# A change to a kernel

A Trainium2 kernel in raw Bass. Each change is traced through the code before it is run; then its result is given, and at the end why.

## The inputs

From the reference program:

~~~python
D_MODEL = 2048
BATCH = 1
SEQ = 256
DEPTH = 2
CTX_LEN = 256
GRID_W = 64
D_MIX = D_MODEL
D_CONV = D_MIX // 2
D_RET = D_MIX - D_CONV
RET_HEADS = 8
RET_HEAD_DIM = D_RET // RET_HEADS
CONV_WIDTH = 3
CHUNK = 128
D_IN = 4 * D_CONV + 4 * D_RET
ROPE_BASE = 10000.0
RET_DECAY_OFFSET = 5.0
EPS = 1e-6
DEPTH_2 = 1
HEAD_DIM = 128
MIX_WIDTH = D_MODEL
N_HEADS_TOTAL = MIX_WIDTH // HEAD_DIM
N_HEADS_SB = N_HEADS_TOTAL // 2
N_HEADS_DIL = N_HEADS_TOTAL - N_HEADS_SB
SB_WIDTH = N_HEADS_SB * HEAD_DIM
DIL_WIDTH = N_HEADS_DIL * HEAD_DIM
IN_WIDTH = 3 * (SB_WIDTH + DIL_WIDTH)
IN_SPLITS = (SB_WIDTH, 2 * SB_WIDTH, 3 * SB_WIDTH, 3 * SB_WIDTH + DIL_WIDTH, 3 * SB_WIDTH + 2 * DIL_WIDTH)
D_FF = -(-8 * D_MODEL // (3 * 256)) * 256
PLI_DIM = 256
BLOCK = 128
DIL_GROUPS = ((128, 1), (512, 4), (2048, 16))
NUM_BUCKETS = 32
MAX_DISTANCE = 2048
RMS_EPS = 1e-6
_first_inputs = second_inputs
_narrow_inputs = second_inputs
_drawn_inputs = setup_inputs
def setup_inputs(seed=0):
    out = dict(first_inputs(seed))
    for name, value in second_inputs(seed + 1).items():
        if name != "x":
            out[name + "_2"] = value
    return out
def setup_inputs(seed=0):
    import zlib
    import numpy as np
    out = dict(_drawn_inputs(seed))
    spreads = {}
    factors = {}
    for name, (base, spread) in spreads.items():
        noise = np.random.default_rng([zlib.crc32(name.encode()), seed]).standard_normal(out[name].shape)
        drawn = base * np.exp(spread * noise) if base else spread * noise
        out[name] = jnp.asarray(drawn.astype(out[name].dtype))
    for name, factor in factors.items():
        out[name] = (out[name] * factor).astype(out[name].dtype)
    return out
~~~

## The kernel

This version passes the check below. Parts that the changes do not touch are left out, as marked.

~~~python
import numpy as np
import concourse.bass as bass
import concourse.mybir as mybir
from contextlib import ExitStack, contextmanager
P = 128
D = 2048
KT = D // P
TOK = 256
HALF = 1024
HEADS = 8
FF = 5632
FKT = FF // P
EPS = 1e-6
SLOTS = 4
LEAD = 3
SIDE_SLOTS = 2
SIDE_CHUNKS = 16
PHASES = [
    ("mod0", 8, 8, 1024), ("in0_conv", 7, 8, 1024), ("in0_ret", 8, 8, 1024),
    ("out0", 4, 8, 1024), ("in1_conv", 8, 8, 1024),
    ("in1_ret", 8, 8, 1024), ("out1", 4, 8, 1024), ("sb", 8, 8, 768), ("dil", 8, 8, 768),
    ("out2", 4, 8, 1024), ("ffn_up", 22, 8, 1024), ("ffn_down", 4, 22, 1024),
    ("proj", 1, 4, 1024), ("gate", 4, 8, 1024),
]
BASE, SHAPE = {}, {}
# ... lines 26 to 43 left out
LINKS = {'pool_ret': 1, 'act_in0_conv': 7, 'act_in0_ret': 7, 'act_out0': 4, 'act_in1_conv': 0, 'act_in1_ret': 0, 'act_sb': 8, 'act_dil': 8, 'act_ffn_up': 0, 'act_gate': 0, 'dve_mod0': 0, 'dve_in0_conv': 11, 'dve_in0_ret': 14, 'dve_out0': 0, 'dve_mod1': 0, 'dve_in1_conv': 6, 'dve_in1_ret': 6, 'dve_sb': 8, 'dve_dil': 10, 'dve_ffn_up': 0, 'dve_gate': 2, 'pe_mod0': 0, 'pe_in0_conv': 0, 'pe_in0_ret': 0, 'pe_out0': 0, 'pe_mod1': 0, 'pe_in1_conv': 0, 'pe_in1_ret': 0, 'pe_sb': 0, 'pe_dil': 0, 'pe_ffn_up': 0, 'pe_gate': 0}
# ... lines 45 to 62 stand in the diff
    pos = np.arange(TOK)
# ... lines 64 to 68 left out
    rows = lambda a: np.concatenate([a, a], 1).reshape(2, P, 256).transpose(1, 0, 2).reshape(P, 512)
# ... lines 70 to 84 left out
    onehot = (np.arange(32)[:, None] == bucket[None, :]) & (dist >= 0)[None, :]
    times = (dist <= 128).astype(int) + (dist % 4 == 0) + (dist % 16 == 0)
    times = np.where(dist >= 0, times, 0)
    add = np.where(times > 0, np.log(np.maximum(times, 1)), -1e30)
# ... lines 89 to 96 left out
    def link(self, ins):
        self.n += 1
        ins.then_inc(self.sem, 1)
        self.eng.wait_ge(self.sem, self.at + self.total + self.n)
# ... lines 101 to 108 left out
def over_chunks(eng, chain, key, chunks, paired, body, lag=1):
# ... lines 110 to 132 left out
def build(nc, a, out):
    F32, F32R = mybir.dt.float32, mybir.dt.float32r
    ALU, ACT, AX = mybir.AluOpType, mybir.ActivationFunctionType, mybir.AxisListType
# ... lines 136 to 142 stand in the diff
        raw = sb(top, "raw", [P, SLOTS, 1024])
# ... lines 144 to 147 left out
        ssq = sb(top, "ssq", [P, 4, 4])
        rstd = sb(top, "rstd", [P, 4])
        rstd_root = sb(top, "rstd_root", [P, 4])
# ... lines 151 to 156 stand in the diff
        a_raw = sb(first, "a_raw", [P, 2, 1024])
# ... lines 158 to 160 left out
        gates = sb(layer, "gates", [P, 2, D])
# ... lines 162 to 172 left out
        u = sb(layer, "u", [P, 4, 512])
# ... lines 174 to 185 stand in the diff
        mv = sb(layer, "mv", [P, 4, 2])
# ... lines 187 to 221 stand in the diff
        ffn.close()
        pli = ExitStack()
# ... lines 224 to 235 left out
        main = [top.enter_context(nc.psum_tensor(f"main{i}", [P, 512], F32)) for i in range(4)]
        aux = [top.enter_context(nc.psum_tensor(f"aux{i}", [P, 512], F32)) for i in range(4)]
# ... lines 238 to 245 left out
        eaten = sem("eaten")
        a_in = [sem(f"a_in{i}") for i in range(2)]
        x_cols = [sem(f"x_cols{i}") for i in range(4)]
        free_a, free_d = sem("free_a"), sem("free_d")
        for n in ("side_col half_a half_d side_used side_sum side_T loads_c loads_p act_chain dve_chain pool_chain "
                  "consts lgx lgd cx cz csplit a_hi_split a_lo_split a_eaten sq_done sq_used x_scaled md_c md_T md_d mg_s mg_d mg_w mg_in mg1_in norm_sum norm_root norm_rstd xs_a xs_d tmp_a tmp_d "
                  "wide_in xT_ready h_hi_ready h_ready cv_y cv_q cv_done cf_s cf_q cf_r y_scaled "
# ... lines 253 to 259 stand in the diff
        amat = lambda n: maskd[:, 768 + ATTN_MATS.index(n) * P:768 + (ATTN_MATS.index(n) + 1) * P]
        wd = lambda n: wide[:, WIDE.index(n) * 512:(WIDE.index(n) + 1) * 512]
        wd3 = lambda n: wd(n).rearrange("p (b q) -> p b q", b=2)
        col = lambda n, j=0: cols[:, ds(COLS[n] + j, 1)]
        colv = lambda n, w: cols[:, COLS[n]:COLS[n] + w]
        x3 = X[:, :].rearrange("p (t d) -> p t d", t=4)
        rr = X[:, 2 * D:4 * D].rearrange("p (t d) -> p t d", t=2)
        y_of = [X[:, :].rearrange("p (k n) -> p k n", n=512),
                X[:, 2 * D:4 * D].rearrange("p (k n) -> p k n", n=256)]
        tokens = [4, 2]
        by_act = {"in0_conv", "in0_ret", "in1_conv", "in1_ret", "sb", "dil", "out2", "ffn_down", "gate"}
        done_a, done_d, na, nd = {}, {}, 1, 1
        for name, c, per, w in PHASES:
            done_a[name], done_d[name] = na, nd
            evacuated = {"mod0": 0, "in0_conv": 8, "proj": 0}.get(name, c)
            nd += evacuated
# ... lines 276 to 281 stand in the diff
                return BASE[name] + c * SHAPE[name][1]
            return BASE[name] + (c + 1) * SHAPE[name][1]
# ... lines 284 to 286 left out
        def conv_psum(L, par, i):
# ... lines 288 to 295 stand in the diff
            return act_hi[:, 0:D]
        def prep_index(n):
            return {1: 2, 3: 3, 5: 4, 7: 5}[n]
        def norm_groups(k):
            return {0: (0, 1), 2: (2,), 4: (3,)}.get(k, ())
        def norm_bank(T, kg, kk):
            if T == 4:
                return aux[kk], 0
            return aux[2 * (kg % 2) + kk // 2], 256 * (kk % 2)
# ... lines 305 to 318 left out
        def head_steps(front, back, name, e, par, k):
            front(name, e, par, k)
            if isinstance(e, int) and e == 0:
                if name == "dil":
                    back("sb", 7, 1, k)
# ... lines 324 to 331 stand in the diff
                    head_steps(front, back, "dil", 7, 1, j)
                elif what[0] == "b":
                    back("dil", 7, 1, j)
                else:
                    split(j)
# ... lines 337 to 398 left out
        def _(pool):
# ... lines 400 to 405 left out
            for L in range(2):
# ... lines 407 to 419 left out
                with pool.Fori(0, 8) as e, ch.turn("pool_conv", e, 8):
                    pool.wait_ge(s["cv_y"], 8 * L + e + 1)
                    ch.link(nc.gpsimd.tensor_tensor(out=squares(W), in0=kT[:, 0:W], in1=kT[:, 0:W], op=ALU.mult))
                    nc.gpsimd.tensor_tensor(out=acc[:, 0:W], in0=acc[:, 0:W], in1=squares(W), op=ALU.add).then_inc(s["cv_q"], 1)
                    pool.wait_ge(s["cv_q"], 9 * L + e + 2)
# ... lines 425 to 431 stand in the diff
                    ch.link(nc.gpsimd.tensor_tensor(out=dflat[:, 512:1024], in0=dflat[:, 512:1024], in1=wd("dscale"), op=ALU.mult))
                    pool.wait_ge(s["rt_ec"], 8 * L + e + 1)
                    nc.gpsimd.tensor_tensor(out=dflat[:, 0:512], in0=dflat[:, 0:512], in1=dtmp[:], op=ALU.add).then_inc(s["rt_D"], 1)
                    pool.wait_ge(s["rt_D"], 8 * L + e + 1)
                if L == 0:
# ... lines 437 to 441 left out
                    pool.wait_ge(s["p_lo_ready"], 8)
                    pool.wait_ge(s["p_hi_ready"], 8)
                    pool.dma_start(x3[:, 0:2, :], a["x"].rearrange("(t p) d -> p t d", p=P)).then_inc(s["x_in"], 16)
                    pool.dma_start(x3[:, 2:4, :], a["ctx"].rearrange("(t p) d -> p t d", p=P)).then_inc(s["x_in"], 16)
# ... lines 446 to 462 stand in the diff
            pool.dma_start(ptok[:], a["pT"]).then_inc(s["pt_in"], 16)
        @block.scalar
        def _(act):
# ... lines 466 to 469 left out
            def split(p, slot):
                if isinstance(p, int) and p >= PIECES:
                    return
                act.wait_ge(raw_in[slot], 16 * ((p - slot) // SLOTS) + 16 if isinstance(p, int) else 4 * (p - slot) + 16)
                if not (isinstance(p, int) and p < SLOTS):
                    act.wait_ge(eaten, p - SLOTS + 1)
                A(w_hi[:, slot, :], raw[:, slot, :], ACT.Copy).then_inc(hi_split, 1)
# ... lines 477 to 524 left out
            def sqrt_table():
                ch.link(A(table[:], col("eps"), ACT.Sqrt))
            def norm_root(n, T, scale=1.0 / D):
                act.wait_ge(s["norm_sum"], n + 1)
                A(rstd_root[:, 0:T], rstd[:, 0:T], ACT.Sqrt, bias=col("eps"), scale=scale).then_inc(s["norm_root"], 1)
# ... lines 530 to 535 left out
            def norm_step(n, L, A_cols, B_cols, kg):
# ... lines 537 to 552 left out
# ... lines 553 to 558 stand in the diff
                    m = 4 * prep_index(n) + kg
                    act.wait_ge(s["xT_ready"], m - 7)
# ... lines 561 to 570 left out
                    act.sem_inc(s["pre_sq"], 1)
                if k == 6:
                    norm_root(n, 2)
            def conv(L, e, par, k):
                W = tokens[L] * P
                if k == 0:
# ... lines 577 to 583 stand in the diff
            def ret(L, e, k):
                T = tokens[L]
                if k == 0:
                    act.wait_ge(s["rt_y"], 8 * L + e + 1)
# ... lines 588 to 600 left out
                if k == 2:
                    act.wait_ge(s["rt_T"], 8 * L + e + 1)
                    A(qT[:, 0:T * P], aux[0][:, 0:T * P], ACT.Copy).then_inc(s["rt_qa"], 1)
                if k == 6:
                    act.wait_ge(s["rt_v"], 8 * L + e + 1)
                    A(root[:, 0:T], mv[:, 0:T, 1], ACT.Sqrt, bias=col("eps")).then_inc(s["rt_sq"], 1)
# ... lines 607 to 613 stand in the diff
                A(dflat[:, 0:512], wd("dctxf"), ACT.Exp, scale=lg[:, ds(h, 1)])
# ... lines 615 to 626 left out
            def split_step(n, hi, src, W, k):
                A(hi[:, 2 * k * W:2 * (k + 1) * W], src(k), ACT.Copy).then_inc(s["p_hi_ready"], 1)
            def out_layer(L, e, k):
                T = tokens[L]
                if k == 1:
                    for t in range(T):
                        act.wait_ge(s["out_x"], 16 * L + T * e + t + 1)
                        pause()
# ... lines 635 to 640 stand in the diff
                    act.wait_ge(s["norm_rstd"], 4)
                    if not (isinstance(n, int) and n == 0):
                        act.wait_ge(s["a_y"], n)
# ... lines 644 to 659 left out
                    act.sem_inc(s["d_p"], 1)
# ... lines 661 to 673 left out
            def plain_out(name, e, par, k):
                if k == 0:
                    act.wait_ge(free_a, done_a[name] + e)
                    act.wait_ge(eaten, chunk_end(name, e))
                    for t in range(2):
                        pause()
                        ins = A(xs2[:, t, :], main[2 * par + t][:, :], ACT.Square, accum_out=ssq[:, t, ds(e, 1)])
                    ins.then_inc(free_a, 1)
            def ffn_up(e, par, k):
                if k == 0:
                    act.wait_ge(s["f_g"], e + 1)
                    A(fs, fs, ACT.Silu).then_inc(s["f_s"], 1)
# ... lines 686 to 761 left out
            for L in range(2):
# ... lines 763 to 771 left out
                def ret_start(k):
                    conv(L, 7, 1, k)
                    if k == 7:
# ... lines 775 to 795 stand in the diff
            phase("ffn_up", lambda k: prepare(5, ln("ffnpre"), k), ffn_up)
# ... lines 797 to 824 left out
        def _(dve):
            ch = Chain(dve, s["dve_chain"])
            V = nc.vector
            def split(p, slot):
                if isinstance(p, int) and p >= PIECES:
                    return
                dve.wait_ge(hi_split, p + 1)
                V.tensor_tensor(out=w_lo[:, slot, :], in0=raw[:, slot, :], in1=w_hi[:, slot, :].bitcast(F32), op=ALU.subtract).then_inc(lo_split, 1)
# ... lines 833 to 893 left out
            def norm_sum(n, T, to):
                V.tensor_reduce(out=rstd[:, 0:T], in_=ssq[:, 0:T, :], axis=AX.X, op=ALU.add).then_inc(s["norm_sum"], 1)
                dve.wait_ge(s["norm_root"], n + 1)
                V.reciprocal(out=to[:, 0:T], in_=rstd_root[:, 0:T]).then_inc(s["norm_rstd"], 1)
                dve.wait_ge(s["norm_rstd"], n + 1)
# ... lines 899 to 917 left out
                V.tensor_tensor(out=act_lo[:, cs], in0=u[:].rearrange("p t n -> p (t n)"), in1=act_hi[:, cs].bitcast(F32), op=ALU.subtract).then_inc(s["h_ready"], 1)
                dve.wait_ge(s["h_ready"], m + 1)
            def norm_step(n, T, tmp, hi, lo, A_cols, B_cols, kg):
# ... lines 921 to 936 left out
                ins.then_inc(s["h_ready"], 1)
# ... lines 938 to 943 stand in the diff
# ... lines 944 to 966 left out
                if k == 4:
                    low(3)
                if k == 6:
                    dve.wait_ge(s["pre_sq"], prep_index(n) - 2)
                    norm_sum(n, 2, scale_h)
            def conv(L, e, par, k):
                T = tokens[L]
                S2, W = T // 2, T * P
# ... lines 975 to 988 left out
                if k == 4:
                    dve.wait_ge(s["half_d"], bank_by_bank[f"in{L}_conv"][1] + e + 1)
                    V.tensor_tensor(out=kT[:, 0:W], in0=kT[:, 0:W], in1=u[:, 1, 0:W], op=ALU.mult).then_inc(s["cv_y"], 1)
# ... lines 992 to 998 stand in the diff
                V.reciprocal(out=msb[:, 0:tokens[L] * P], in_=dtmp[:, 0:tokens[L] * P]).then_inc(s["cf_r"], 1)
            def ret(L, e, k):
# ... lines 1001 to 1021 left out
                    V.tensor_tensor(out=qk[:], in0=qk[:], in1=rot, op=ALU.add).then_inc(s["rt_rope"], 1)
# ... lines 1023 to 1046 left out
                if k == 6:
# ... lines 1048 to 1050 left out
                    for t in range(T):
                        ins = V.tensor_scalar(out=kT[:, t * P:(t + 1) * P], in0=aux[1][:, t * P:(t + 1) * P], scalar1=mv[:, t, 0:1],
# ... lines 1053 to 1059 stand in the diff
                                    scalar2=None, op0=ALU.mult).then_inc(s["rt_y"], 1)
                    dve.wait_ge(s["rt_y"], n + 2)
            def split_step(n, hi, lo, src, W, k):
                dve.wait_ge(s["p_hi_ready"], 8 * n + k + 1)
                V.tensor_tensor(out=lo[:, 2 * k * W:2 * (k + 1) * W], in0=src(k), in1=hi[:, 2 * k * W:2 * (k + 1) * W].bitcast(F32), op=ALU.subtract).then_inc(s["p_lo_ready"], 1)
# ... lines 1065 to 1112 left out
                        V.tensor_reduce(out=rmax[:, 1:2], in_=t1[:, 256:384], axis=AX.X, op=ALU.max, negate=True).then_inc(s["d_L"], 1)
# ... lines 1114 to 1137 left out
                    V.tensor_scalar(out=y_of[1][:, ds(n, 1), :].rearrange("p a n -> p (a n)"), in0=aux[0][:, 0:256], scalar1=col("head", n), scalar2=None,
                                    op0=ALU.mult).then_inc(s["a_y"], 1)
                    dve.wait_ge(s["a_y"], n + 2)
            def plain_out(name, row, e, par, k):
                if k == 0:
                    dve.wait_ge(free_a, done_a[name] + e + 1)
                    cs = ds(e * 512, 512)
                    for t in range(2):
                        ins = V.tensor_tensor(out=rr[:, t, cs], in0=main[2 * par + t][:, :], in1=row[:, cs], op=ALU.mult)
                    ins.then_inc(free_d, 1)
# ... lines 1148 to 1157 left out
                    V.tensor_tensor(out=blocks(fs), in0=blocks(main[2 * par][:, :]), in1=inv, op=ALU.mult).then_inc(s["f_g"], 1)
# ... lines 1159 to 1162 left out
                    V.tensor_tensor(out=ff, in0=ff, in1=fs, op=ALU.mult).then_inc(s["f_p"], 1)
# ... lines 1164 to 1166 left out
                    V.tensor_tensor(out=f_lo[:, sl], in0=ff, in1=f_hi[:, sl].bitcast(F32), op=ALU.subtract).then_inc(s["f_lo"], 1)
# ... lines 1168 to 1176 left out
                    V.tensor_copy(out=inv_row[:], in_=aux[0][:, 0:256]).then_inc(s["inv_in"], 1)
# ... lines 1178 to 1186 left out
                        V.tensor_tensor(out=xt, in0=xt, in1=sig[:, t, :], op=ALU.add).then_inc(s["gt_x"], 1)
# ... lines 1188 to 1263 left out
            for p in (LAST + 1, LAST + 2):
                split(p, p % SLOTS)
# ... lines 1266 to 1271 stand in the diff
                phase("in1_conv", lambda k: [layer_step(1, a_layer, b_layer, kg) for kg in norm_groups(k)], lambda e, par, k: conv(1, e, par, k))
            norm = 0
            for L in range(2):
# ... lines 1275 to 1280 left out
                def ret_start(k):
                    conv(L, 7, 1, k)
                    if k == 7:
# ... lines 1284 to 1318 stand in the diff
            dve.wait_ge(free_d, done_d["ffn_up"])
# ... lines 1320 to 1334 left out
        def _(pe):
# ... lines 1336 to 1338 left out
            def piece(name, c, cs, k, parts, tw):
                chunks, per, w = SHAPE[name]
                slot = (BASE[name] + (c if isinstance(c, int) else cs) * per + k) % SLOTS
                n = w // 2
# ... lines 1343 to 1351 stand in the diff
                for t, (bank, c0, c1, stat) in enumerate(parts):
# ... lines 1353 to 1412 left out
            def rows(hi, lo, T, blocks):
                def make(t):
                    return lambda kt: tuple(x[:, kt * T * P + t * P:kt * T * P + (t + 1) * P] for x in (hi, lo))
                return [(bank, c0, c1, make(t)) for t, bank, c0, c1 in blocks]
# ... lines 1417 to 1430 left out
            def stay_warm(bank, n):
                for _ in range(n):
                    mm(bank[:, 0:P], mat("ident"), mat("ones"), start=True, stop=True)
            def norm_T(n, T, xs, kg):
                m = 4 * prep_index(n) + kg
                if T == 4:
                    pe.wait_ge(s["xs_a"], m - 7)
                    pe.wait_ge(s["xs_d"], m - 7)
                    pe.wait_ge(s["tmp_a"], m)
                    pe.wait_ge(s["tmp_d"], m)
                else:
                    pe.wait_ge(s["x_grp"], m - 11)
                    pe.wait_ge(s["h_ready"], m - 1 if kg > 0 else m)
                for kk in range(4):
                    bank, c0 = norm_bank(T, kg, kk)
                    for t in range(T):
                        src = xs[t][:, kk * P:(kk + 1) * P] if T == 4 else x3[:, t, (4 * kg + kk) * P:(4 * kg + kk + 1) * P]
                        ins = tr(bank[:, c0 + t * P:c0 + (t + 1) * P], src)
                ins.then_inc(s["xT_ready"], 1)
            def norm_head(n, T, xs, before, warm):
                def step(k):
                    for kg in norm_groups(k):
                        if kg == 0:
                            if T == 2:
                                pe.wait_ge(free_a, done_a[before] - (1 if before in ("ffn_up", "gate") else 0))
                                pe.wait_ge(free_d, done_d[before] - 1)
                            stay_warm(main[0] if T == 2 else aux[3], warm[0])
                        norm_T(n, T, xs, kg)
                    if k == 0:
                        if T == 4:
                            pe.wait_ge(free_d, done_d[before])
                        stay_warm(main[0], warm[1])
                    if k % 2 == 0:
                        pe.wait_ge(s["h_ready"], 4 * prep_index(n) + k // 2 + 1)
                return step
# ... lines 1466 to 1594 left out
            for L in range(2):
# ... lines 1596 to 1611 left out
                out_parts = (lambda par: rows(act_hi, act_lo, 4, [(t, main[t], 0, 512) for t in range(4)])) if L == 0 else \
                    (lambda par: rows(act_hi, act_lo, 2, [(t, main[2 * par + t], 0, 512) for t in range(2)]))
                def ret_last(j):
# ... lines 1615 to 1649 stand in the diff
                if k == 7:
                    pe.wait_ge(s["inv_d"], 1)
# ... lines 1652 to 1690 left out
def kernel(**inputs):
# ... lines 1692 to 1707 left out
    for L in range(2):
# ... lines 1709 to 1712 left out
    for L in range(2):
# ... lines 1714 to 1722 left out
    column = lambda v: v.reshape(-1, P).T
    vec = []
    for name in COLS:
        L = int(name[-1]) if name[-1] in "01" else 0
        vec.append({
# ... lines 1728 to 1734 stand in the diff
# ... lines 1735 to 1753 left out
~~~

## The check

Each version is built for the chip and then run in the instruction-level simulator with its race detector on. The run must end, and the outputs must be finite and agree with the reference within bounds. A version can fail by a data race, a semaphore race, a deadlock, NaN or inf, wrong values, a read of memory that it has not written, or a refusal by the build. The simulator fills memory that was never written with NaN and refuses most reads of bytes that still belong to an earlier tile.

## Change 1, to the kernel above

~~~diff
--- before.py
+++ after.py
@@ -45,18 +45,17 @@
 COLS, _n = {}, 0
 for _name, _w in [("norm0", 16), ("norm1", 16), ("bmod0", 32), ("bside", 64), ("convw0", 24),
                   ("convw1", 24), ("convn0", 8), ("convn1", 8), ("retn0", 8), ("retn1", 8),
-                  ("mixpre", 16), ("head", 16), ("ffnpre", 16), ("pli", 16), ("eps", 1)]:
+                  ("fin", 16), ("mixpre", 16), ("head", 16), ("ffnpre", 16), ("pli", 16), ("eps", 1)]:
     COLS[_name] = _n
     _n += _w
 NCOLS = _n
 MATS = ["ident", "ones"]
-ATTN_MATS = ["later", "flip"]
+ATTN_MATS = ["later"]
 WIDE = ["cos", "sin", "dpos", "dneg", "dscale", "dctxf", "dctxb"]
 def shape_constants():
     i = np.arange(P)
     mats = {
         "ident": np.eye(P), "later": i[:, None] > i[None, :], "ones": np.ones((P, P)),
-        "flip": i[:, None] + i[None, :] == P - 1,
     }
     f = 32
     inv = (np.float32(10000.0) ** (-np.arange(f, dtype=np.float32) / np.float32(f))).astype(np.float32)
@@ -136,7 +135,7 @@
     ds = bass.ds
     top = ExitStack()
     sb = lambda scope, n, shape, dt=F32: scope.enter_context(nc.sbuf_tensor(n, shape, dt))
-    scratch = nc.dram_tensor("bias_by_distance", [HEADS, 384], F32, kind="Internal").ap()
+    scratch = nc.dram_tensor("bias_by_distance", [HEADS, P, 384], F32, kind="Internal").ap()
     gate_rows = nc.dram_tensor("gate_rows", [3, KT, P], F32, kind="Internal").ap()
     with top:
         X = sb(top, "X", [P, 4 * D])
@@ -151,6 +150,9 @@
         table = sb(top, "table", [P, 1])
         scale_h = sb(top, "scale_h", [P, 4])
         layer = ExitStack()
+        mix_a = sb(top, "mix_a", [P, KT])
+        ssq_fin = sb(top, "ssq_fin", [P, 2, 4])
+        sum_fin = sb(top, "sum_fin", [P, 2])
         act_hi = sb(layer, "act_hi", [P, KT * 512], F32R)
         act_lo = sb(layer, "act_lo", [P, KT * 512], F32R)
         first = ExitStack()
@@ -174,12 +176,13 @@
         qk = sb(layer, "qk", [P, 2, 256])
         qT = sb(layer, "qT", [P, 512])
         kT = sb(layer, "kT", [P, 512])
-        sT = sb(layer, "sT", [P, 4, 256])
+        scores = sb(layer, "scores", [P, 2560])
+        sT = scores[:, 0:1024].rearrange("p (b q) -> p b q", b=4)
+        zr = scores[:, 1024:1536].rearrange("p (t n) -> p t n", t=4)
+        decay = scores[:, 1536:2560].rearrange("p (b q) -> p b q", b=4)
         rot = sT[:, 2:4, :]
         sTc = qk
-        g = sT[:, :, :].rearrange("p b q -> p (b q)")[:, 0:516].rearrange("p (b n) -> p b n", b=2)
-        zr = sb(layer, "zr", [P, 4, 128])
-        decay = sb(layer, "decay", [P, 4, 256])
+        g = scores[:, 0:1024][:, 0:516].rearrange("p (b n) -> p b n", b=2)
         dtmp = sb(layer, "dtmp", [P, 512])
         acc = decay[:, 0:2, :].rearrange("p b q -> p (b q)")
         stats = sb(layer, "stats", [P, 4, 6])
@@ -187,35 +190,38 @@
         root = sb(layer, "root", [P, 4])
         msb = sb(layer, "msb", [P, 512])
         layer.close()
-        block2 = ExitStack()
-        h_hi = sb(block2, "h_hi", [P, KT * 256], F32R)
-        h_lo = sb(block2, "h_lo", [P, KT * 256], F32R)
-        xs2 = sb(block2, "xs2", [P, 2, 512])
-        inv_row = sb(block2, "inv_row", [P, 256])
+        bias = scores[:, 0:2048].rearrange("p (h n) -> p h n", h=HEADS)
         attn = ExitStack()
+        quarters = sb(attn, "quarters", [P, 4, KT * 256], F32R)
+        mix_hi, mix_lo = quarters[:, 1, :], quarters[:, 3, :]
+        o_hi, o_lo = quarters[:, 0, :], quarters[:, 2, :]
+        u2s = sb(attn, "u2", [P, 2, 2, 384])
+        on = sb(attn, "on", [P, 2, 128])
+        hjunk = sb(attn, "hjunk", [P, P])
+        rsums = sb(attn, "rsum", [P, 2, 2])
+        hsq = sb(attn, "hsq", [P, 2])
+        hroot = sb(attn, "hroot", [P, 2])
+        hr = sb(attn, "hr", [P, 2])
+        rmax = sb(attn, "rmax", [P, 2])
+        spare = sb(attn, "spare", [P, 116])
+        mixrow = sb(attn, "mixrow", [P, D])
         maskd = sb(attn, "maskd", [P, 2 * 384 + len(ATTN_MATS) * P])
-        bias = sb(attn, "bias", [P, HEADS, 256])
-        hankel = sb(attn, "hankel", [P, HEADS, 256])
         onehot = sb(attn, "onehot", [32, 384])
         relb = sb(attn, "relb", [32, HEADS])
         dadd = sb(attn, "dadd", [HEADS, 384])
         ext = sb(attn, "ext", [HEADS, 384])
-        mixrow = sb(attn, "mixrow", [P, D])
-        u2s = sb(attn, "u2", [P, 2, 2, 384])
         qkT = sb(attn, "qkT", [P, 512])
         t1 = sb(attn, "t1", [P, 384])
         t2 = sb(attn, "t2", [P, 384])
         t3 = sb(attn, "t3", [P, 384])
         t4 = sb(attn, "t4", [P, 384])
         aT = sb(attn, "aT", [P, 384])
-        on = sb(attn, "on", [P, 2, 128])
-        rsums = sb(attn, "rsum", [P, 2, 2])
-        hjunk = sb(attn, "hjunk", [P, P])
-        hsq = sb(attn, "hsq", [P, 2])
-        hroot = sb(attn, "hroot", [P, 2])
-        hr = sb(attn, "hr", [P, 2])
-        rmax = sb(attn, "rmax", [P, 2])
         attn.close()
+        block2 = ExitStack()
+        h_hi = sb(block2, "h_hi", [P, KT * 256], F32R)
+        h_lo = sb(block2, "h_lo", [P, KT * 256], F32R)
+        xs2 = sb(block2, "xs2", [P, 2, 512])
+        inv_row = sb(block2, "inv_row", [P, 256])
         ffn = ExitStack()
         f_hi = sb(ffn, "f_hi", [P, FKT * 256], F32R)
         f_lo = sb(ffn, "f_lo", [P, FKT * 256], F32R)
@@ -253,7 +259,7 @@
                   "p_hi_ready p_lo_ready rt_dz rt_e rt_ec stats_done msb_read act_pause rt_D rt_rope rt_z rt_T "
                   "rt_qa rt_kd rt_s rt_sT rt_o rt_v rt_sq rt_n rt_yT rt_y out_x x_in gate_row x_grp pre_sq mask_in "
                   "bT bT2 bT3 bT4 bT5 mix_in fr_in pt_in p_ready px_h pj_done bank_done a_T a_qk a_z s_l s_lk s_lat s_s s_e a_aT a_o "
-                  "a_sq a_n a_yT a_y d_L d_p d_pT d_r f_g f_s f_p inv_d inv_T inv_in f_hi f_lo gt_x stored out_sq").split():
+                  "a_sq a_n a_yT a_y d_L d_p d_pT d_r f_g f_s f_p inv_d inv_T inv_in f_hi f_lo fin_sq fin_x gt_x stored out_sq").split():
             sem(n)
         s = S
         mat = lambda n: mats[:, MATS.index(n) * P:(MATS.index(n) + 1) * P]
@@ -276,6 +282,9 @@
             na += evacuated if name in by_act else 0
         bank_by_bank = {"in0_conv": (0, 0), "in0_ret": (8, 8), "out0": (16, 16), "in1_conv": (16, 28), "in1_ret": (24, 36)}
         paired = {n: n not in ("in0_conv", "in0_ret", "in1_ret", "out0") for n, *_ in PHASES}
+        follows = {n: None for n, *_ in PHASES}
+        for (before, *_), (n, *_) in zip(PHASES, PHASES[1:]):
+            follows[n] = before if paired[before] and paired[n] and n != "gate" and before != "proj" else None
         banks = {"in0_ret": 0, "out0": 24, "in1_ret": 36}
         def chunk_end(name, c):
             if name == "in0_conv":
@@ -288,8 +297,8 @@
             bank, c0 = conv_bank(L, par, i)
             return bank[:, c0:c0 + tokens[L] * P]
         squared = [u[:, 0:2, :].rearrange("p t n -> p (t n)"), u[:, 2:4, :].rearrange("p t n -> p (t n)"),
-                   sT[:].rearrange("p b q -> p (b q)"), decay[:].rearrange("p b q -> p (b q)")]
-        zflat = zr[:].rearrange("p t n -> p (t n)")
+                   scores[:, 0:1024], scores[:, 1536:2560]]
+        zflat = scores[:, 1024:1536]
         def squares(W):
             return qk[:].rearrange("p t n -> p (t n)")[:, 0:W]
         def act_hi_scratch():
@@ -324,8 +333,8 @@
             else:
                 back(name, e - 1, 1 - par, k)
         def last_head(front, back, split, k):
-            todo = {0: ["f0", "s0", "f1", "s1"], 1: ["f2", "s2"], 2: ["f3", "s3"], 3: ["f4", "s4"], 4: ["f5", "f6", "s5"],
-                    5: ["f7", "b3", "s6"], 6: ["b4", "b5"], 7: ["b7", "s7"]}[k]
+            todo = {0: ["f0"], 1: ["f1", "s6"], 2: ["f2", "f3"], 3: ["f4"], 4: ["f5", "f6"], 5: ["f7", "b3", "b4", "b5"],
+                    6: ["b7", "s7"], 7: []}[k]
             for what in todo:
                 j = int(what[1])
                 if what[0] == "f":
@@ -425,7 +434,7 @@
                 if L == 0:
                     pool.wait_ge(s["wide_in"], 16)
                 with pool.Fori(0, 8) as e, ch.turn("pool_ret", e, 8):
-                    dflat = decay[:].rearrange("p b q -> p (b q)")
+                    dflat = scores[:, 1536:2560]
                     pool.wait_ge(s["rt_e"], 8 * L + e + 1)
                     nc.gpsimd.tensor_tensor(out=dflat[:, 512:1024], in0=dflat[:, 512:1024], in1=dtmp[:], op=ALU.mult).then_inc(s["rt_dz"], 1)
                     pool.wait_ge(s["rt_dz"], 8 * L + e + 1)
@@ -446,17 +455,18 @@
                     pool.wait_ge(s["out_x"], 16)
                     pool.dma_start(gates[:, 1, :], a["rows"][0, :].partition_broadcast(P)).then_inc(s["gate_row"], 16)
                     pool.dma_start(gates[:, 0, :], gate_rows[2, :, :].rearrange("j p -> (j p)").partition_broadcast(P)).then_inc(s["mg1_in"], 16)
-            pool.wait_ge(s["eaten"], chunk_end("out1", 3))
+            pool.wait_ge(s["rt_rope"], 16)
             pool.dma_start(onehot[:], a["onehot"]).then_inc(s["bT"], 16)
             pool.dma_start(relb[:], a["rel_bias"]).then_inc(s["bT"], 16)
             pool.dma_start(dadd[:], a["dadd"]).then_inc(s["bT"], 16)
             pool.dma_start(maskd[:], a["maskd"]).then_inc(s["mask_in"], 16)
-            pool.wait_ge(s["x_grp"], 4)
+            pool.wait_ge(s["bT3"], 1)
+            pool.dma_start(scratch, ext[:].unsqueeze(1).to_broadcast([HEADS, P, 384])).then_inc(s["bT4"], 16)
+            pool.wait_ge(s["bT4"], 16)
+            pool.wait_ge(s["rt_y"], 17)
+            pool.dma_start(bias[:], bass.AP(tensor=scratch.tensor, offset=P - 1, ap=[[383, P], [384 * P, HEADS], [1, 256]])).then_inc(s["bT5"], 16)
+            pool.wait_ge(s["fin_x"], 8)
             pool.dma_start(mixrow[:], a["rows"][1, :].partition_broadcast(P)).then_inc(s["mix_in"], 16)
-            pool.wait_ge(s["bT3"], 1)
-            pool.dma_start(scratch, ext[:]).then_inc(s["bT4"], 16)
-            pool.wait_ge(s["bT4"], 16)
-            pool.dma_start(hankel[:], bass.AP(tensor=scratch.tensor, offset=0, ap=[[1, P], [384, HEADS], [1, 256]])).then_inc(s["bT5"], 16)
             pool.wait_ge(s["eaten"], chunk_end("ffn_up", 21))
             pool.dma_start(frow[:], a["rows"][2, :].partition_broadcast(P)).then_inc(s["fr_in"], 16)
             pool.wait_ge(s["eaten"], chunk_end("ffn_down", 2) + 13)
@@ -553,6 +563,22 @@
                 A(act_hi[:, kg * 2048:(kg + 1) * 2048], u[:].rearrange("p t n -> p (t n)"), ACT.Copy).then_inc(s["h_hi_ready"], 1)
             a_layer = lambda b, kt: mod_a[:, b, kt:kt + 1]
             b_layer = lambda b, kt: (modT[:, b, kt:kt + 1] if L == 0 else sideT[:, b, 16 + kt:17 + kt])
+            xf = [qT, kT]
+            def mix_group(kg, k):
+                if k == 2:
+                    act.wait_ge(s["x_grp"], kg + 1)
+                    for t in range(2):
+                        ins = A(dtmp[:], xf[t][:], ACT.Square, accum_out=ssq_fin[:, t, kg:kg + 1])
+                        if t == 0:
+                            ch.link(ins)
+                    ins.then_inc(s["fin_sq"], 1)
+                if k == 4:
+                    act.wait_ge(s["xT_ready"], 5 + kg)
+                    for kk in range(4):
+                        kt = 4 * kg + kk
+                        bank, c0 = norm_bank(2, kg, kk)
+                        ins = A(mix_hi[:, kt * 256:(kt + 1) * 256], bank[:, c0:c0 + 256], ACT.Copy, scale=mix_a[:, kt:kt + 1])
+                    ins.then_inc(s["h_hi_ready"], 1)
             def prepare(n, A_cols, k, groups=None):
                 j = prep_index(n) - 3
                 for kg in norm_groups(k) if groups is None else groups:
@@ -577,7 +603,7 @@
                     act.wait_ge(eaten, chunk_end(f"in{L}_conv", e))
                     act.wait_ge(s["cv_done"], 8 * L + e + 1)
                     A(qT[:, 0:W], conv_psum(L, par, 0), ACT.Copy).then_inc(s["half_a"], 1)
-                    A(zr[:].rearrange("p t n -> p (t n)")[:, 0:W], conv_psum(L, par, 2), ACT.Silu).then_inc(free_a, 1)
+                    A(scores[:, 1024:1536][:, 0:W], conv_psum(L, par, 2), ACT.Silu).then_inc(free_a, 1)
             def conv_root(L):
                 act.wait_ge(s["cf_s"], L + 1)
                 A(dtmp[:, 0:tokens[L] * P], aux[0][:, 0:tokens[L] * P], ACT.Sqrt, bias=col("eps"), scale=1.0 / HALF).then_inc(s["cf_q"], 1)
@@ -607,7 +633,7 @@
             def ret_decay(L, e):
                 h = 16 * L + e
                 act.wait_ge(s["rt_sT"], 8 * L + e + 1)
-                dflat = decay[:].rearrange("p b q -> p (b q)")
+                dflat = scores[:, 1536:2560]
                 pause()
                 A(dflat[:, 512:1024], wd("dpos"), ACT.Exp, scale=lg[:, ds(h, 1)])
                 A(dtmp[:], wd("dneg"), ACT.Exp, scale=lg[:, ds(h + 8, 1)]).then_inc(s["rt_e"], 1)
@@ -635,6 +661,9 @@
                         ch.link(A(msb[:], x3[:, t, ds(e * 512, 512)], ACT.Square, accum_out=ssq[:, t, ds(e, 1)]))
                 if k == 2:
                     act.sem_inc(s["out_sq"], 1)
+            def early_heads(j):
+                act.wait_ge(s["a_y"], 2 * j + 3)
+                A(o_hi[:, ds(512 * j, 512)], X[:, ds(2 * D + 512 * j, 512)], ACT.Copy).then_inc(s["p_hi_ready"], 1)
             def front(name, e, par, k):
                 n = e + (8 if name == "dil" else 0)
                 if k == 0:
@@ -775,21 +804,33 @@
                         conv_root(L)
                         act.wait_ge(s["wide_in"], 16)
                 phase(f"in{L}_ret", ret_start, lambda e, par, k: ret(L, e, k))
+                def out_step(L, e, k):
+                    out_layer(L, e, k)
+                    if L == 1:
+                        mix_group(e, k)
                 phase(f"out{L}", lambda k: run_out_head(L, k, lambda j: ret(L, 7, j), lambda j: branch(j, L), lambda: side_columns(SIDE_CHUNKS - 1), lambda: None),
-                      lambda e, par, k: out_layer(L, e, k))
-                sqrt_table()
-                for k in range(3):
-                    out_layer(L, 3, k)
+                      lambda e, par, k: out_step(L, e, k))
+                if L == 0:
+                    sqrt_table()
+                    for k in range(3):
+                        out_layer(L, 3, k)
                 norm += 1
-            norm_root(2, 2)
             ln = lambda name: (lambda b, kt: col(name, kt))
-            phase("sb", lambda k: prepare(3, ln("mixpre"), k), lambda e, par, k: head_steps(front, back, "sb", e, par, k))
-            phase("dil", lambda k: head_steps(front, back, "sb", 7, 1, k), lambda e, par, k: head_steps(front, back, "dil", e, par, k))
-            O = y_of[1]
-            def heads(k):
-                act.wait_ge(s["a_y"], 2 * k + 3)
-                split_step(2, h_hi, lambda k: O[:, 2 * k:2 * k + 2, :].rearrange("p a n -> p (a n)"), 256, k)
-            phase("out2", lambda k: last_head(front, back, heads, k), lambda e, par, k: plain_out("out2", e, par, k))
+            def sb_start(k):
+                out_layer(1, 3, k)
+                mix_group(3, k)
+                if k == 5:
+                    norm_root(2, 2)
+                if k == 6:
+                    act.wait_ge(s["norm_sum"], 4)
+                    A(rstd_root[:, 0:2], sum_fin[:], ACT.Sqrt, bias=col("eps"), scale=1.0 / D).then_inc(s["norm_root"], 1)
+            phase("sb", sb_start, lambda e, par, k: head_steps(front, back, "sb", e, par, k))
+            def dil_step(e, par, k):
+                head_steps(front, back, "dil", e, par, k)
+                if k in (2, 5) and par == 0 and not isinstance(e, int):
+                    early_heads(e - 2 if k == 2 else e - 1)
+            phase("dil", lambda k: head_steps(front, back, "sb", 7, 1, k), dil_step)
+            phase("out2", lambda k: last_head(front, back, early_heads, k), lambda e, par, k: plain_out("out2", e, par, k))
             sqrt_table()
             plain_out("out2", 3, 1, 0)
             norm_root(4, 2)
@@ -938,6 +979,23 @@
                 dve.wait_ge(s["h_ready"], m + 1)
             a_layer = lambda b, kt: mod_a[:, b, kt:kt + 1]
             b_layer = lambda b, kt: (modT[:, b, kt:kt + 1] if L == 0 else sideT[:, b, 16 + kt:17 + kt])
+            xf = [qT, kT]
+            def mix_group(kg, k):
+                if k == 1:
+                    if kg == 0:
+                        dve.wait_ge(s["gate_row"], 16)
+                    else:
+                        dve.wait_ge(s["fin_sq"], kg)
+                    cs = slice(kg * 512, (kg + 1) * 512)
+                    for t in range(2):
+                        ins = V.tensor_tensor(out=xf[t][:], in0=x3[:, t, cs], in1=gates[:, 1, cs], op=ALU.mult)
+                    ins.then_inc(s["x_grp"], 1)
+                if k == 5:
+                    norm_step(3, 2, None, mix_hi, mix_lo, lambda b, kt: mix_a[:, kt:kt + 1], None, kg)
+            def early_heads(j):
+                dve.wait_ge(s["p_hi_ready"], 17 + j)
+                V.tensor_tensor(out=o_lo[:, ds(512 * j, 512)], in0=X[:, ds(2 * D + 512 * j, 512)], in1=o_hi[:, ds(512 * j, 512)].bitcast(F32),
+                                op=ALU.subtract).then_inc(s["p_lo_ready"], 1)
             def prepare(n, A_cols, new_x, k):
                 def x_group(kg):
                     new_x(kg).then_inc(s["x_grp"], 1)
@@ -992,7 +1050,7 @@
                     dve.wait_ge(s["cv_y"], 8 * L + e + 1)
                     dve.wait_ge(free_a, done_a[f"in{L}_conv"] + e + 1)
                     V.scalar_tensor_tensor(out=y_of[L][:, ds(e, 1), :].rearrange("p a n -> p (a n)"), in0=kT[:, 0:W], scalar=col(f"convn{L}", e),
-                                           in1=zr[:].rearrange("p t n -> p (t n)")[:, 0:W], op0=ALU.mult, op1=ALU.mult).then_inc(s["cv_done"], 1)
+                                           in1=scores[:, 1024:1536][:, 0:W], op0=ALU.mult, op1=ALU.mult).then_inc(s["cv_done"], 1)
                     dve.wait_ge(s["cv_done"], 8 * L + e + 2)
             def conv_rstd(L):
                 dve.wait_ge(s["cf_q"], L + 1)
@@ -1053,7 +1111,7 @@
                                               scalar2=root[:, t:t + 1], op0=ALU.subtract, op1=ALU.mult)
                     ch.link(ins)
                     dve.wait_ge(s["rt_z"], n + 1)
-                    V.tensor_tensor(out=kT[:, 0:W], in0=kT[:, 0:W], in1=zr[:].rearrange("p t n -> p (t n)")[:, 0:W], op=ALU.mult).then_inc(s["rt_n"], 1)
+                    V.tensor_tensor(out=kT[:, 0:W], in0=kT[:, 0:W], in1=scores[:, 1024:1536][:, 0:W], op=ALU.mult).then_inc(s["rt_n"], 1)
                 if k == 7:
                     dve.wait_ge(s["rt_yT"], n + 1)
                     V.tensor_scalar(out=y_of[L][:, ds(8 + e, 1), :].rearrange("p a n -> p (a n)"), in0=aux[2][:, 0:W], scalar1=col(f"retn{L}", e),
@@ -1266,6 +1324,7 @@
             def start_layer1():
                 for b in range(2):
                     ch.link(V.scalar_tensor_tensor(out=mod_a[:, b, :], in0=sideT[:, b, 32:48], scalar=1.0, in1=colv("norm1", 16), op0=ALU.add, op1=ALU.mult))
+                ch.link(V.tensor_tensor(out=mix_a[:], in0=colv("fin", 16), in1=colv("mixpre", 16), op=ALU.mult))
                 dve.sem_inc(s["consts"], 1)
                 dve.wait_ge(s["out_sq"], 4)
                 norm_sum(1, 4, rstd)
@@ -1284,35 +1343,60 @@
                         conv_rstd(L)
                         dve.wait_ge(s["wide_in"], 16)
                 phase(f"in{L}_ret", ret_start, lambda e, par, k: ret(L, e, k))
+                def out_step(L, e, par, k):
+                    out_layer(L, e, par, k)
+                    if L == 1:
+                        mix_group(e, k)
+                        if (e, k) == (0, 4):
+                            dve.wait_ge(s["bT2"], 1)
+                            V.tensor_tensor(out=ext[:], in0=aux[3][0:HEADS, 0:384], in1=dadd[:], op=ALU.add).then_inc(s["bT3"], 1)
                 phase(f"out{L}", lambda k: run_out_head(L, k, lambda j: ret(L, 7, j), lambda j: branch(j, L), lambda: side_end(SIDE_CHUNKS - 1),
                                                         gate_turn),
-                      lambda e, par, k: out_layer(L, e, par, k))
-                out_layer(L, 3, 1, 0)
+                      lambda e, par, k: out_step(L, e, par, k))
+                if L == 0:
+                    out_layer(L, 3, 1, 0)
                 norm += 1
-            dve.wait_ge(s["gate_row"], 16)
-            dve.wait_ge(s["out_sq"], 8)
-            norm_sum(2, 2, rstd)
             ln = lambda name: (lambda b, kt: col(name, kt))
-            def final_norm(kg):
-                for t in range(2):
-                    cs = slice(kg * 512, (kg + 1) * 512)
-                    ins = V.scalar_tensor_tensor(out=x3[:, t, cs], in0=x3[:, t, cs], scalar=rstd[:, t:t + 1], in1=gates[:, 1, cs], op0=ALU.mult, op1=ALU.mult)
-                return ins
             def sb_start(k):
-                prepare(3, ln("mixpre"), final_norm, k)
-                if k == 1:
-                    dve.wait_ge(s["bT2"], 1)
-                    V.tensor_tensor(out=ext[:], in0=aux[0][0:HEADS, 0:384], in1=dadd[:], op=ALU.add).then_inc(s["bT3"], 1)
+                if k == 0:
+                    out_layer(1, 3, 1, 0)
+                mix_group(3, k)
+                if k == 5:
+                    dve.wait_ge(s["out_sq"], 8)
+                    norm_sum(2, 2, rstd)
+                    dve.wait_ge(s["fin_sq"], 4)
+                    ch.link(V.tensor_reduce(out=sum_fin[:], in_=ssq_fin[:], axis=AX.X, op=ALU.add))
+                    ch.link(V.tensor_tensor(out=sum_fin[:], in0=sum_fin[:], in1=rstd[:, 0:2], op=ALU.mult))
+                    V.tensor_tensor(out=sum_fin[:], in0=sum_fin[:], in1=rstd[:, 0:2], op=ALU.mult).then_inc(s["norm_sum"], 1)
                 if k == 7:
-                    for j in range(4):
-                        dve.wait_ge(s["bT2"], j + 2)
-                        V.tensor_copy(out=bias[:, 2 * j:2 * j + 2, :].rearrange("p h n -> p (h n)"), in_=aux[j][:, :]).then_inc(s["bT3"], 1)
-            phase("sb", sb_start, lambda e, par, k: head_steps(front, back, "sb", e, par, k))
-            phase("dil", lambda k: head_steps(front, back, "sb", 7, 1, k), lambda e, par, k: head_steps(front, back, "dil", e, par, k))
-            O = y_of[1]
+                    dve.wait_ge(s["norm_root"], 4)
+                    ch.link(V.reciprocal(out=sum_fin[:], in_=rstd_root[:, 0:2]))
+                    V.tensor_tensor(out=scale_h[:, 0:2], in0=sum_fin[:], in1=rstd[:, 0:2], op=ALU.mult).then_inc(s["norm_rstd"], 1)
+                    dve.wait_ge(s["norm_rstd"], 4)
+            def final_x(t, first):
+                xt = x3[:, t, ds(first, 512)]
+                V.scalar_tensor_tensor(out=xt, in0=xt, scalar=rstd[:, t:t + 1], in1=gates[:, 1, ds(first, 512)], op0=ALU.mult, op1=ALU.mult).then_inc(s["fin_x"], 1)
+            def sb_step(e, par, k):
+                head_steps(front, back, "sb", e, par, k)
+                if k == 6:
+                    if isinstance(e, int):
+                        final_x(0, 0)
+                        final_x(1, 0)
+                    elif par == 1:
+                        final_x(0, 256 * e + 256)
+                    else:
+                        final_x(1, 256 * e)
+            def dil_step(e, par, k):
+                if isinstance(e, int) and e == 0 and k == 3:
+                    dve.wait_ge(s["bT5"], 16)
+                head_steps(front, back, "dil", e, par, k)
+                if k in (2, 5) and par == 0 and not isinstance(e, int):
+                    early_heads(e - 2 if k == 2 else e - 1)
+            phase("sb", sb_start, sb_step)
+            phase("dil", lambda k: head_steps(front, back, "sb", 7, 1, k), dil_step)
+            dve.wait_ge(s["fin_x"], 8)
             dve.wait_ge(s["mix_in"], 16)
-            heads = lambda k: split_step(2, h_hi, h_lo, lambda k: O[:, 2 * k:2 * k + 2, :].rearrange("p a n -> p (a n)"), 256, k)
-            phase("out2", lambda k: last_head(front, back, heads, k),
+            phase("out2", lambda k: last_head(front, back, early_heads, k),
                   lambda e, par, k: plain_out("out2", mixrow, e, par, k))
             plain_out("out2", mixrow, 3, 1, 0)
             norm_sum(4, 2, rstd)
@@ -1343,9 +1427,13 @@
                 by_bank = name in bank_by_bank and not paired[name] and not (name != "in0_conv" and isinstance(c, int) and c == 0)
                 before = c + 1 if name == "in0_conv" else c
                 if k == 0 and not by_bank:
-                    back = 1 if paired[name] and not (isinstance(c, int) and c == 0) else 0
+                    back = 1 if paired[name] and (follows[name] or not (isinstance(c, int) and c == 0)) else 0
+                    by_last = follows[name] and isinstance(c, int) and c == 0
                     pe.wait_ge(free_d, done_d[name] + c - back)
-                    pe.wait_ge(free_a, (done_a[name] + c - back) if name in by_act else done_a[name])
+                    if by_last:
+                        pe.wait_ge(free_a, done_a[name] - (1 if by_last in by_act else 0))
+                    else:
+                        pe.wait_ge(free_a, (done_a[name] + c - back) if name in by_act else done_a[name])
                 pe.wait_ge(lo_split, BASE[name] + c * per + k + 1)
                 if name == "gate" and k == 0 and c < 2:
                     pe.wait_ge(s["pj_done"], 3 + c)
@@ -1615,35 +1703,31 @@
                     if L == 0 and j == 3:
                         pe.wait_ge(s["side_T"], SIDE_CHUNKS + 1)
                     ret(L, 7, j)
+                def out_step(e, par, k):
+                    if L == 1:
+                        if (e, k) == (0, 2):
+                            pe.wait_ge(s["bT"], 48)
+                            pe.wait_ge(s["rt_y"], 17)
+                            mm(aux[3][0:HEADS, 0:384], relb[:], onehot[:], start=True, stop=True).then_inc(s["bT2"], 1)
+                        if (e, k) == (1, 3):
+                            pe.wait_ge(s["bT3"], 1)
+                        if k == 3:
+                            norm_T(3, 2, None, e)
                 phase(f"out{L}", lambda k: run_out_head(L, k, ret_last, nothing, lambda: side_total(SIDE_CHUNKS - 1), gate_turn),
-                      lambda e, par, k: None, out_parts, ready=lambda k: pe.wait_ge(s["p_lo_ready"], 8 * L + k + 1))
+                      out_step, out_parts, ready=lambda k: pe.wait_ge(s["p_lo_ready"], 8 * L + k + 1))
             two = lambda hi, lo: (lambda par: rows(hi, lo, 2, [(t, main[2 * par + t], 0, 512) for t in range(2)]))
-            attn_parts = lambda par: rows(h_hi, h_lo, 2, [(t, main[2 * par + t], 0, 384) for t in range(2)])
-            sb_norm = norm_head(3, 2, None, "sb", (26, 10))
+            attn_parts = lambda par: rows(mix_hi, mix_lo, 2, [(t, main[2 * par + t], 0, 384) for t in range(2)])
             def sb_start(k):
-                if k == 2:
-                    pe.wait_ge(s["bT3"], 1)
-                sb_norm(k)
-                if k == 1:
-                    pe.wait_ge(s["bT"], 48)
-                    mm(aux[0][0:HEADS, 0:384], relb[:], onehot[:], start=True, stop=True).then_inc(s["bT2"], 1)
+                if k == 3:
+                    norm_T(3, 2, None, 3)
+                if k % 2 == 0:
+                    pe.wait_ge(s["h_ready"], 13 + k // 2)
                 if k == 7:
                     pe.wait_ge(s["mask_in"], 16)
-                    pe.wait_ge(s["bT5"], 16)
-                    for j in range(4):
-                        mm(aux[j][:, :], amat("flip"), hankel[:, 2 * j:2 * j + 2, :].rearrange("p h n -> p (h n)"), start=True, stop=True).then_inc(s["bT2"], 1)
-            def sb_step(e, par, k):
-                if k == 1:
-                    pe.wait_ge(s["bT3"], 5)
-                head_steps(front, back, "sb", e, par, k)
+            sb_step = lambda e, par, k: head_steps(front, back, "sb", e, par, k)
             phase("sb", sb_start, sb_step, attn_parts)
             phase("dil", lambda k: head_steps(front, back, "sb", 7, 1, k), lambda e, par, k: head_steps(front, back, "dil", e, par, k), attn_parts)
-            def out2_split(j):
-                if j == 0:
-                    pe.wait_ge(free_a, done_a["out2"] - 1)
-                    pe.wait_ge(free_d, done_d["out2"] - 1)
-                    stay_warm(main[0], 14)
-            phase("out2", lambda k: last_head(front, back, out2_split, k), lambda e, par, k: None, two(h_hi, h_lo), ready=lambda k: pe.wait_ge(s["p_lo_ready"], 16 + k + 1))
+            phase("out2", lambda k: last_head(front, back, nothing, k), lambda e, par, k: None, two(o_hi, o_lo), ready=lambda k: pe.wait_ge(s["p_lo_ready"], 16 + k + 1))
             up_norm = norm_head(5, 2, None, "ffn_up", (18, 6))
             def up_start(k):
                 up_norm(k)
@@ -1728,7 +1812,7 @@
             "norm": lambda: column(x["norm_w"][L]), "bmod": lambda: column(x["b_mod"][0][:4096]),
             "bside": lambda: column(np.concatenate([x["b_mod"][0][4096:], x["b_mod"][1]])),
             "convw": lambda: column(x["conv_w"][L].reshape(-1)), "convn": lambda: column(x["conv_norm_w"][L]),
-            "retn": lambda: column(x["ret_norm_w"][L]), "mixpre": lambda: column(x["ln_mix_pre_2"][0]),
+            "retn": lambda: column(x["ret_norm_w"][L]), "fin": lambda: column(x["final_norm_w"]), "mixpre": lambda: column(x["ln_mix_pre_2"][0]),
             "head": lambda: column(x["ln_head_2"][0]), "ffnpre": lambda: column(x["ln_ffn_pre_2"][0]),
             "pli": lambda: column(x["ln_pli_2"][0]),
             "eps": lambda: np.full((P, 1), EPS, np.float32),
~~~

### Trace

1. Hunks in order.
 - COLS gains "fin" (16). ATTN_MATS loses "flip".
 - DRAM `scratch` becomes [8,128,384].
 - `mix_a`, `ssq_fin`, `sum_fin` are added.
 - `scores` [P,2560] replaces `sT`, `zr` and `decay`; `bias` becomes a view of it.
 - `attn` moves before `block2` and opens with `quarters`, which holds `mix_hi/lo` and `o_hi/o_lo`.
 - Semaphores `fin_sq` and `fin_x` and the table `follows` are added.
 - The `last_head` schedule changes.
 - Pool loads onehot and masks after `rt_rope` 16, builds the bias by DMA, and loads `mixrow` after `fin_x` 8.
 - ACT and DVE gain `mix_group`, `early_heads` and a new `sb_start`; DVE gains `final_x`.
 - PE gets new bank waits at chunk 0, a bias matmul in aux[3] during out1, and `norm_T(3, ...)` in out1.
 - Attention now reads mix_hi/lo and out2 reads `two(o_hi, o_lo)`.
 - The host supplies the "fin" column.

2. Algebra of the folded norm. `norm_T` with T=2 transposes raw `x3`, and ACT scales by `mix_a = fin * mixpre`. The second statistic is the sum of (x·fin)² times rstd twice; the root is taken with 1/D, and `scale_h = sum_fin * rstd`. That is both norms in one factor. The counts fit: `norm_sum(2,...)` makes norm_sum 3, the extra multiply makes it 4, ACT answers norm_root 3 and 4, and norm_rstd ends at 4, which `act.wait_ge(s["norm_rstd"], 4)` expects. This closes.

3. Bias DMA. The offset is 127 + 383p + 49152h + j, which is row p at column 127−p+j, so bias[p,h,j] = ext[h,127−p+j]. The removed flip of hankel gave ext[q+j] with q = 127−p, the same. The largest column is 127+255 = 382, inside 384. `pool.wait_ge(s["bT4"], 16)` stands between the DRAM write and read, as the Trainium skill's DMA page asks for a dependent DMA. Sound.

4. Is aux[3] used twice at once in out1? PE writes it at (0,2), and DVE reads it at (0,4) and raises bT3. `norm_bank(2, kg, kk)` with kg=1 returns aux[2] and aux[3], and PE waits bT3 ≥ 1 at (1,3) before that transpose. kg=2 returns to aux[0] and aux[1] with h_ready ≥ 13, which is group 0 finished (m=12, count 13). Closed. The DVE lines of `out_layer` that would order its x3 write before the new read in `mix_group` are left out.

5. `final_x` count. Body e=0 gives two. In the loop, e=1,3,5 (par 1) give t=0 at 512, 1024, 1536; e=2,4,6 give t=1 at 512, 1024, 1536. Total 8, matching fin_x 8, with every column once.

6. `early_heads` count. In dil, e=2,4,6 give j = 0,2,4 at k=2 and j = 1,3,5 at k=5; `last_head` adds s6 and s7. Eight in all. DVE waits p_hi_ready 17+j, after the 16 of the two layers; PE waits p_lo_ready 16+k+1. s7 needs a_y 17, set by b7, which stands immediately before it at k=6, ahead of piece 7. No cycle shows. The source X[:, 2D+512j : +512] is y_of[1] rows 2j and 2j+1, as before.

7. Addresses of the new scopes. `layer.close()`, then `attn = ExitStack()` with `quarters`, then `attn.close()`, then `block2`, then `ffn`. Both attn and block2 therefore start at the base released by `layer`. In bytes per partition from that base:
 - quarters: 4 × 16·256·4 = 65536. Quarter 0 (o_hi) 0–16384, quarter 1 (mix_hi) 16384–32768, quarter 2 (o_lo) 32768–49152, quarter 3 (mix_lo) 49152–65536.
 - block2: h_hi 0–16384, h_lo 16384–32768, xs2 [2,512] fp32 32768–36864, inv_row 36864–37888.
 act_hi and act_lo are 32768 each, so layer 1's 256-wide operands use quarters 0 and 2, and writing mix_hi/lo in quarters 1 and 3 during out1 is safe. From u2s to spare the sizes sum to 6144+1024+512+16+32+464 = 8192, so they cover about gates[:,0] if gates follows act_lo, leaving mixrow almost wholly on gates[:,1]. That explains the fin_x wait.

8. Who touches block2 before attention's buffers are dead? Before the change attn sat above block2, and xs2, in block2 with h_hi/h_lo, shared no bytes with them. Now xs2 covers quarters[:,2,0:1024], which is o_lo for kt 0 to 3. Users of xs2 in out2: `plain_out`, not altered by any hunk, has `ins = A(xs2[:, t, :], main[2 * par + t][:, :], ACT.Square, accum_out=ssq[:, t, ds(e, 1)])`. The phase passes `lambda e, par, k: plain_out("out2", e, par, k)`, and the explicit `plain_out("out2", 3, 1, 0)` after the phase shows the body lags one chunk: e=0 runs while PE is on chunk 1.

9. Does a wait hold that write behind PE's reads of o_lo? ACT waits `free_a, done_a[name] + e` and `eaten, chunk_end(name, e)`. For e=0 the second is BASE+8, so only chunk 0's eight pieces are finished. PE's operand is `two(o_hi, o_lo)` for all four chunks; pieces 0 and 1 of each chunk take kt 0 to 3, o_lo columns 0 to 1023. In chunk 1 PE fills main[2] and main[3], the other pair, with back=1, so `pe.wait_ge(free_a, done_a[name] + c - back)` does not wait for chunk 0's squares. PE's piece 0 of chunk 1 reads o_lo[:,0:512] while ACT writes the same 2048 bytes as xs2[:,0,:]. The overview page of the Trainium skill says engines run in parallel and synchronize only through semaphores; nothing printed orders this pair.

10. Could the values survive? Chunk 2 waits for chunk 0's evacuation, so its pieces 0 and 1 certainly take squares of out2's sums in place of the low parts for kt 0 to 3. The result would also be wrong, but the overlap in chunk 1 comes first.

11. Do h_hi and h_lo have the same trouble? norm 5 writes them after out2's statistics, when out2's operands are finished with. inv_row lies over o_lo columns 1024–1279 but is filled only at ffn time. Only xs2 is live too early.

12. Remaining places. maskd, onehot and dadd load after rt_rope 16 onto layer bytes whose names are in left-out lines, so that overlap cannot be settled. `follows` relaxes chunk 0's bank waits by one chunk, consistent with paired banks. Neither outranks step 9.

13. Weighing: the xs2 overlay on o_lo is met on every schedule, as an unordered ACT write against PE reads at out2's second chunk, with wrong sums following from chunk 2. Detection by the race detector is the likelier first failure; wrong values rank second.

Verdict before the run: it fails with a data race (chance of passing: 6 in 100).

### Result

The version failed with a data race.

~~~text
RaceCondition: Single-core race (core 0)
WRITE(xs2) without proper synchronization with prior op READ(quarters) which is PE instruction #10099, but this WRITE is only synchronized with PE instructions through #10096.
Prior Instruction I-14895 :  PE Matmult out=[dt.float32@main2_set:[[512, 128], [1, 512]]] in=[dt.float32r@w_hi_set:[[4096, 128], [1, 512]], dt.float32r@quarters_set+8192:[[16384, 128], [1, 128]]] start_tensor_calc=False stop_tensor_calc=False tile_size=(128, 128) tile_position=(0, 0) 
Current Instruction I-3642 : ACT Activation out=[dt.float32@xs2_set:[[1024, 128], [1, 512]], dt.float32@ssq_set:[[16, 128], [1, 1]]] in=[dt.float32@main0_set:[[512, 128], [1, 512]], 0, 1, 0] func=ActivationFunctionType.Square 
~~~

## Trying a fix

Steps 8 and 9 found this. WRITE(xs2) from main0, I-3642, is chunk 0's square; READ(quarters), I-14895, is PE #10099 into main2, unordered beyond #10096. A repair can use junk bytes dead throughout out2: mix_hi, allocated by placing `xs2` before `h_lo`.

~~~diff
--- before.py
+++ after.py
@@ -220,6 +220,6 @@
         block2 = ExitStack()
         h_hi = sb(block2, "h_hi", [P, KT * 256], F32R)
+        xs2 = sb(block2, "xs2", [P, 2, 512])
         h_lo = sb(block2, "h_lo", [P, KT * 256], F32R)
-        xs2 = sb(block2, "xs2", [P, 2, 512])
         inv_row = sb(block2, "inv_row", [P, 256])
         ffn = ExitStack()
~~~

Now xs2 takes bytes 16384 to 20480, inside mix_hi, whose last reads precede chunk 0's `eaten` count. Then h_lo ends at 36864, over o_lo's first 4096 bytes, but norm 5 writes it after out2's last statistics, as it must for h_hi over o_hi. Totals and later addresses stay. The remaining risk is an overlap in left-out lines, such as the early mask loads, or a later fault that this stop hid. Chance of passing: 85 in 100.

The patched version deadlocked.

~~~text
DeadlockException: Deadlock detected!
simulate(): machine quiescent with 47 timeline(s) still parked — deadlock:
  core 0 I-1228: parked on SemWait { wait: SyncWait { sync_type: semaphore, id: 108, ant_name: Some("eaten"), wait_mode: sem_ge_imm, wait_value: Some(712), wait_reg: None }, receive_overhead_ns: 8 }
  core 0 I-15456: parked on DeviceAcquire { device: Engine { engine: PE, component: WAIT_STAGE }, role: OTHER, parts: DeviceParts { mask: 65535, mode: 0 } }
  core 0 I-15456: parked on SemWait { wait: SyncWait { sync_type: semaphore, id: 227, ant_name: Some("inv_d"), wait_mode: sem_ge_imm, wait_value: Some(1), wait_reg: None }, receive_overhead_ns: 29 }
  core 0 I-15457: parked on DeviceAcquire { device: Engine { engine: PE, component: WAIT_STAGE }, role: OTHER, parts: DeviceParts { mask: 65535, mode: 0 } }
[cut]
~~~

### A second try, on top of the first

The xs2 race is gone, and a count error that it hid shows. PE I-15456 waits for `inv_d` 1, likely in the start of ffn_up at k 7; `eaten` 712 is Pool's wait for `chunk_end("ffn_up", 21)`. The message is cut there. DVE's `prepare` waits at k 6 for `pre_sq` ≥ `prep_index(n) - 2`, which is 2 for norm 5. ACT's `prepare` supplies `act.sem_inc(s["pre_sq"], 1)`, likely once per call, but the change replaced `prepare(3, ...)` by `mix_group`, which raises none. So the count stands at 1, DVE never sums norm 5, and `inv_d` never comes. Norm 7, wanting 3, has the same lack. A repair can supply norm 3's missing increment or lower the DVE threshold. Raising it in ACT's `sb_start` restores every later count, those of left-out lines included.

~~~diff
--- before.py
+++ after.py
@@ -821,4 +821,5 @@
                 mix_group(3, k)
                 if k == 5:
+                    act.sem_inc(s["pre_sq"], 1)
                     norm_root(2, 2)
                 if k == 6:
~~~

ACT raises `pre_sq` to 1 in sb's start and to 2 in `prepare(5)`, so DVE's wait for 2 still stands behind norm 5's squares, and norm 7 again finds 3. The other counts of norm 3 agree: x_grp 4, xT_ready 8, h_ready 16, norm_sum 4, norm_root 4. No buffer moves. What remains is a fault in the later phases, which have not yet run under the new layout, or in left-out lines. Chance of passing: 84 in 100.

The patched version passed the check.

The run passed, so it confirms both repairs together; the first hunk alone deadlocked, and the second was not run alone. The patched version was not run on a chip. The patch cures both faults: it gives up no overlap in out2 and keeps the whole change. The added `pre_sq` increment adds no wait. That DVE's stop at norm 5 also withheld `inv_d`, and how often ACT's `prepare` raises `pre_sq`, were readings of left-out lines, which the pass fits. The try's "once per call" should read once per norm: `prepare` is called for each k, and the thresholds rise by one from norm to norm. No other printed place needs mending.

## Why change 1 failed

The rule is from the overview page of the Trainium skill: engines run in parallel and only semaphores order them. Where two buffers share bytes and one engine writes what another still has to read, such an order is needed, even where the scratch write itself was not edited. Before the change `attn` stood above a still open `block2`, and `xs2`, in `block2` with the operands `h_hi` and `h_lo`, shared no bytes with them.

The second rule is that a wait for an absolute count needs every increment that the count includes. Removing one call takes its increment from every later wait on that semaphore, so each must be supplied again or the waits lowered. Until the change, `prepare(3, ...)` fed `pre_sq` for norm 3.

On a chip. The first fault would do harm too, since chunk 2 waits for chunk 0's squares and then reads them as `o_lo`.

The trace in hindsight. The forecast was right. Steps 7 to 9 decided it and hold: the byte map put `xs2` on `o_lo`, and the two ACT waits did not cover chunk 1.

One fault was missed. Steps 2 and 12 checked the norm counts and the bank waits but never `pre_sq`, though both its increment and `dve.wait_ge(s["pre_sq"], prep_index(n) - 2)` were printed. The first try's forecast allowed for a fault that the stop hid, without naming it; the deadlock showed it, and the patched version supplies the increment.

Step 12's overlap of onehot, maskd and dadd rested on left-out lines; the patched version keeps those loads and shows no race there in the simulator. Step 10's wrong sums were not reached by any run.

To carry over. When a change reorders allocation scopes, add up byte offsets and check even unedited scratch writes against the operands now sharing those bytes. When it removes a call, recount each semaphore that call used to raise.
